# A change to a kernel

A Trainium2 kernel in Tile. Each change is traced through the code before it is run; then its result is given, and at the end why.

## The inputs

From the reference program:

~~~python
D_MODEL = 1024
BATCH = 1
SEQ = 256
DEPTH = 1
HEAD_DIM = 64
N_GROUPS = 4
GROUP_WIDTH = D_MODEL // N_GROUPS
H_FOX = GROUP_WIDTH // HEAD_DIM
H_DIFF = GROUP_WIDTH // HEAD_DIM
DIFF_QK_DIM = HEAD_DIM // 2
H_DSA = GROUP_WIDTH // HEAD_DIM
H_IDX = 4
D_IDX = 64
K_SEL_MAX = 256
CONV_CH = GROUP_WIDTH
CONV_WIDTH = 31
Q_BLOCK = 128
NUM_BUCKETS = 32
MAX_DISTANCE = 128
N_BIAS_HEADS = H_DIFF + H_DSA
N_EXPERTS = 32
TOP_K = 4
D_FF = D_MODEL
SWIGLU_LIMIT = 7.0
SWIGLU_ALPHA = 1.702
FORGET_BIAS_INIT = 4.0
DEEPNORM_ALPHA = (2 * DEPTH) ** 0.25
DEEPNORM_BETA = (8 * DEPTH) ** -0.25
LN_EPS = 1e-5
IN_WIDTHS = (GROUP_WIDTH, GROUP_WIDTH, GROUP_WIDTH, H_FOX,
             GROUP_WIDTH, GROUP_WIDTH, GROUP_WIDTH,
             GROUP_WIDTH, GROUP_WIDTH, GROUP_WIDTH, H_IDX * D_IDX, D_IDX, H_IDX,
             2 * CONV_CH)
N_IN = sum(IN_WIDTHS)
SPLIT_POINTS = tuple(sum(IN_WIDTHS[:i + 1]) for i in range(len(IN_WIDTHS) - 1))
V_SLOTS = (2, 6, 9)
F_SLOT = 3
~~~

The reference program's inputs, by name, type and shape:

~~~text
x: float32 [1, 256, 1024]
rel_bias: float32 [32, 8]
w_in: float32 [1, 1024, 3144]
forget_b: float32 [1, 4]
diff_lambda: float32 [1, 4, 32]
diff_norm_g: float32 [1, 64]
conv_w: float32 [1, 31, 256]
conv_b: float32 [1, 256]
conv_ln_g: float32 [1, 256]
conv_ln_b: float32 [1, 256]
w_out: float32 [1, 1024, 1024]
ln1_g: float32 [1, 1024]
ln1_b: float32 [1, 1024]
router_w: float32 [1, 1024, 32]
router_b: float32 [1, 32]
w_gu: float32 [1, 32, 1024, 2048]
b_gu: float32 [1, 32, 2048]
w_down: float32 [1, 32, 1024, 1024]
b_down: float32 [1, 32, 1024]
ln2_g: float32 [1, 1024]
ln2_b: float32 [1, 1024]
~~~

## The kernel

This version passes the check below.

~~~python
import math
from contextlib import ExitStack
import numpy as np
import concourse.bass as bass
import concourse.tile as tile
from concourse import mybir
from concourse.bass import ds
import concourse._compat as _compat
def _warn_once_fixed(msg, *args, **kwargs):
    pass
_compat.warn_once_per_call_stack = _warn_once_fixed
_compat.log.warn_once_per_call_stack = _warn_once_fixed
try:
    bass.log.warn_once_per_call_stack = _warn_once_fixed
except Exception:
    pass
F32 = mybir.dt.float32
F32R = mybir.dt.float32r
I32 = mybir.dt.int32
AF = mybir.ActivationFunctionType
OP = mybir.AluOpType
AX = mybir.AxisListType
PSUM = bass.MemoryType.PSUM
PE, DVE, ACT, SP = (mybir.EngineType.PE, mybir.EngineType.DVE, mybir.EngineType.Activation,
                    mybir.EngineType.SP)
L, D, E, SLOTS = 256, 1024, 32, 32
ALPHA = 2 ** 0.25
EPS = 1e-5
LAMBDA_INIT = 0.8 - 0.6 * math.exp(0.0)
NEG = -1e30
BIG = 3e38
RING = 16
SLOT = 2048
KEEP = 6
CT = 16
_W = (256, 256, 256, 4, 256, 256, 256, 256, 256, 256, 256, 64, 4, 512)
_N = ("fq", "fk", "fv", "ff", "dq", "dk", "dv", "sq", "sk", "sv", "iq", "ik", "iw", "cu")
_OFF = {n: (sum(_W[:i]), w) for i, (n, w) in enumerate(zip(_N, _W))}
CHUNKS = (("iq",), ("ik", "iw", "ff"), ("cu", 0), ("cu", 1), ("dq",), ("dk",), ("dv",), ("sq",), ("sk",), ("sv",),
          ("fq",), ("fk",), ("fv",))
def _cols(c):
    if len(c) == 2:
        o = _OFF[c[0]][0] + 256 * c[1]
        return [(o, 256)]
    return [_OFF[n] for n in c]
CW = [sum(w for _, w in _cols(c)) for c in CHUNKS]
NWI = len(CHUNKS)
_CONST = [("ident", 128), ("tri", 128), ("ones", 128), ("strict", 128), ("iota", 128), ("causal", 256),
          ("krow", 32), ("kcol", 2), ("sigma", 32), ("rep", 128), ("qmask", 4),
          ("half", 1), ("hmask", 2)]
_PAR = [("fb", 4), ("rb", 32), ("lam", 128), ("dng", 1), ("cw", 62), ("cb", 2), ("clg", 2), ("clb", 2),
        ("g1", 8), ("b1", 8), ("rw", 256)]
PK = {}
_o = 0
for _n, _w in _CONST + _PAR:
    PK[_n] = (_o, _w)
    _o += _w
PKW = _o
SIGMA = [0, 22, 14, 10, 21, 7, 18, 1, 19, 5, 11, 28, 24, 4, 8, 20, 15, 6, 23, 3, 17, 25, 12, 26, 2, 27, 9, 13, 16, 29,
         30, 31]
NPASS = [-(-min(L, 4 * L // max(1, _r)) // 32) for _r in SIGMA]
def _buckets():
    n = np.arange(L)
    nf = np.maximum(n, 1).astype(np.float32)
    large = 16 + (np.log(nf / np.float32(16)) / np.float32(math.log(128 / 16)) * np.float32(16)).astype(np.int32)
    return np.where(n < 16, n, np.minimum(large, 31))
def layout(x, rel_bias, w_in, forget_b, diff_lambda, diff_norm_g, conv_w, conv_b, conv_ln_g, conv_ln_b,
           w_out, ln1_g, ln1_b, router_w, router_b, w_gu, b_gu, w_down, b_down, ln2_g, ln2_b):
    f = np.float32
    A = {}
    A["xt"] = np.ascontiguousarray(x[0].T.reshape(8, 128, L).transpose(1, 0, 2))
    A["xs"] = np.ascontiguousarray(x[0].reshape(2, 128, D).transpose(1, 0, 2))
    for i, c in enumerate(CHUNKS):
        w = np.concatenate([w_in[0][:, o:o + n] for o, n in _cols(c)], axis=1)
        A[f"wi{i}"] = np.ascontiguousarray(w.reshape(8, 128, CW[i]).transpose(1, 0, 2)).reshape(128, 8 * CW[i])
    wo = w_out[0].reshape(4, 2, 128, D)[[1, 2, 3, 0]].transpose(0, 2, 1, 3)
    A["wo"] = np.ascontiguousarray(wo).reshape(4, 128, SLOT)
    we = np.empty((E, 12, 128, SLOT), f)
    we[:, 0:8].reshape(E, 8, 128, 4, 2, 256)[...] = (
        w_gu[0].reshape(E, 8, 128, 4, 256, 2).transpose(0, 1, 2, 3, 5, 4))
    we[:, 8:12].reshape(E, 2, 2, 128, 2, D)[...] = w_down[0].reshape(E, 2, 2, 2, 128, D).transpose(0, 3, 1, 4, 2, 5)
    A["we"] = we
    A["bg"] = np.ascontiguousarray(b_gu[0].reshape(E, 4, 256, 2).transpose(1, 0, 3, 2)).reshape(128, 512)
    A["bd"] = b_down[0]
    A["rows"] = np.stack([np.concatenate([g[0], b[0]]) for g, b in ((ln1_g, ln1_b), (ln2_g, ln2_b))])
    i = np.arange(128)
    P = {}
    P["ident"] = (i[:, None] == i[None]).astype(f)
    P["tri"] = (i[:, None] <= i[None]).astype(f)
    P["strict"] = (i[:, None] < i[None]).astype(f)
    P["iota"] = np.broadcast_to(np.arange(1, 129, dtype=f), (128, 128))
    k = np.arange(L)
    P["causal"] = np.where(k[None] <= i[:, None] + 128, 0.0, NEG).astype(f)
    P["ones"] = np.ones((128, 128), f)
    e = np.arange(E)
    key = np.where(e < 1, 1e5, -e)
    P["krow"] = np.broadcast_to(key, (128, E))
    P["kcol"] = np.stack([key, e], axis=1)[i % E]
    P["sigma"] = np.broadcast_to(SIGMA, (128, E))
    P["rep"] = (i[:, None] % E == i[None] % E).astype(f)
    P["qmask"] = (i[:, None] // 32 == np.arange(4)[None]).astype(f)
    P["half"] = np.full((128, 1), -0.5)
    P["hmask"] = (i[:, None] // 64 == np.arange(2)[None]).astype(f)
    P["fb"] = np.broadcast_to(forget_b, (128, 4))
    P["rb"] = np.broadcast_to(router_b, (128, 32))
    P["lam"] = np.broadcast_to(diff_lambda.reshape(1, 128), (128, 128))
    P["dng"] = np.tile(diff_norm_g[0], 2)[:, None]
    P["cw"] = conv_w[0].T.reshape(2, 128, 31).transpose(1, 0, 2).reshape(128, 62)
    for n, a in (("cb", conv_b), ("clg", conv_ln_g), ("clb", conv_ln_b)):
        P[n] = a[0].reshape(2, 128).T
    P["g1"] = ln1_g[0].reshape(8, 128).T
    P["b1"] = ln1_b[0].reshape(8, 128).T
    P["rw"] = router_w[0].reshape(8, 128, 32).transpose(1, 0, 2).reshape(128, 256)
    A["pk"] = np.ascontiguousarray(np.concatenate([np.asarray(P[n], f) for n, _ in _CONST + _PAR], axis=1))
    dist = i[:, None] + 128 - k[None]
    t5 = rel_bias[_buckets()[np.maximum(dist, 0)]]
    t5 = np.where((dist >= 0)[..., None], t5, f(NEG)).astype(f)
    A["t5"] = np.ascontiguousarray(t5.transpose(0, 2, 1))
    return A
def body(ctx, tc, nc, A, out, dbg=None):
    pk_p = ctx.enter_context(tc.tile_pool(name="pk", bufs=1))
    ring = ctx.enter_context(tc.tile_pool(name="ring", bufs=1))
    ps = ctx.enter_context(tc.tile_pool(name="ps", bufs=1, space=PSUM))
    ctx.enter_context(tc.manual_schedule())
    free_slots = list(range(RING))
    V, S, T, G = nc.vector, nc.scalar, nc.tensor, nc.gpsimd
    def dump(name, t):
        if dbg and name in dbg:
            nc.sync.dma_start(dbg[name], t)
    def bank(tag, shape, name=None):
        return ps.tile(shape, F32, name=name or tag, tag=tag)
    srcs = [(A[f"wi{i}"], 8 * CW[i]) for i in range(NWI)] + [(A["wo"][c], SLOT) for c in range(4)]
    srcs += [(A["we"][0, c], SLOT) for c in range(12)]
    tiles, fixed, where = [], {}, {}
    def slot(name="s", stay=False):
        i = free_slots.pop(0)
        t = fixed.get(i)
        if t is None:
            t = ring.tile([128, SLOT], F32, name=f"{name}{len(where)}", tag=f"w{i}")
            if stay:
                fixed[i] = t
        where[id(t)] = i, t
        return t
    def prefetch(keep, most=32):
        while len(free_slots) > keep and len(tiles) < min(len(srcs), most):
            src, w = srcs[len(tiles)]
            t = slot("w", len(tiles) >= NWI + 4)
            nc.sync.dma_start(t[:, :w], src)
            tiles.append(t)
    def free(*ts, keep=KEEP):
        free_slots.extend(where[id(t)][0] for t in ts)
        prefetch(keep)
    pk = pk_p.tile([128, PKW], F32, name="pkt")
    def par(n):
        o, w = PK[n]
        return pk[:, o:o + w]
    ident = par("ident")
    bg = pk_p.tile([128, 512], F32, name="bg")
    bd = pk_p.tile([32, D], F32, name="bd")
    R1 = pk_p.tile([128, 2, 32], F32, name="R1")
    gates = pk_p.tile([128, 2, 32], F32, name="gates")
    fe = ExitStack()
    fp = fe.enter_context(tc.tile_pool(name="fe", bufs=1))
    fw = fe.enter_context(tc.tile_pool(name="few", bufs=2))
    xt = fp.tile([128, 8, L], F32, name="xt", tag="xt")
    xhl = [slot(), slot()]
    xh, xl = [t.rearrange("p (k n) -> p k n", k=8) for t in xhl]
    t5 = fp.tile([128, 8, L], F32, name="t5", tag="t5")
    nc.sync.dma_start(xt[:, 0:4], A["xt"][:, 0:4])
    prefetch(KEEP, 1)
    nc.sync.dma_start(xt[:, 4:8], A["xt"][:, 4:8])
    prefetch(KEEP, 3)
    nc.sync.dma_start(pk, A["pk"])
    prefetch(KEEP, 6)
    nc.sync.dma_start(t5, A["t5"])
    prefetch(KEEP)
    nc.scalar.dma_start(bg, A["bg"])
    nc.scalar.dma_start(bd, A["bd"])
    def warm(tag, n):
        p = bank(tag, [128, 128], "warm")
        for _ in range(n):
            T.matmul(p, ident, ident, start=True, stop=True)
    def rsqrt(t):
        G.tensor_tensor(t, t, par("half").to_broadcast(list(t.shape)), op=OP.pow)
    def R(t):
        return t.bitcast(F32R)
    def split(hi, lo, src):
        S.activation(R(hi), src, AF.Copy)
        V.tensor_tensor(R(lo), src, hi, op=OP.subtract)
    def mm3(o, l, r, first, last):
        for i, (x, y) in enumerate(((0, 0), (0, 1), (1, 0))):
            T.matmul(o, R(l[x]), R(r[y]), start=first and i == 0, stop=last and i == 2)
    for a in (0, 4):
        split(xh[:, a:a + 4], xl[:, a:a + 4], xt[:, a:a + 4])
    W, hi = {}, {}
    def view(t, c):
        return t[:, :8 * CW[c] if c < NWI else SLOT].rearrange("p (k n) -> p k n", k=8 if c < NWI else 2)
    def prep_hi(c):
        hi[c] = [slot("h")]
        S.activation(R(view(hi[c][0], c)), view(tiles[c], c), AF.Copy)
    def prep_lo(c, eng=V):
        hi[c].append(slot("l"))
        W[c] = [view(t, c) for t in hi[c]]
        eng.tensor_tensor(R(W[c][1]), view(tiles[c], c), W[c][0], op=OP.subtract)
        free(tiles[c], keep=KEEP)
    def prep(c, eng=V):
        prep_hi(c)
        prep_lo(c, eng)
    def done(c, keep=KEEP):
        free(*hi.get(c, [tiles[c]]), keep=keep)
    def projT(c, tag, rows=(128, 128)):
        p = bank(tag, [128, len(rows), L], "pj")
        for b, n in enumerate(rows):
            for k in range(8):
                o = slice(b * 128, b * 128 + n)
                if c in W:
                    mm3(p[:n, b], [w[:, k, o] for w in W[c]], (xh[:, k], xl[:, k]), k == 0, k == 7)
                else:
                    T.matmul(p[:n, b], view(tiles[c], c)[:, k, o], xt[:, k], start=k == 0, stop=k == 7)
        return p
    def projR(c, p, tbs=(0, 1)):
        for tb in tbs:
            s = slice(tb * 128, tb * 128 + 128)
            for k in range(8):
                mm3(p[:, tb], (xh[:, k, s], xl[:, k, s]), [w[:, k] for w in W[c]], k == 0, k == 7)
    def evac(name, p, scale=1.0, tag=None):
        t = fp.tile([128, 2, 256], F32, name=name, tag=tag or name)
        S.activation(t, p, AF.Copy, scale=scale)
        return t
    mx = fp.tile([128, 4, 2, 4], F32, name="mx")
    sm = fp.tile([128, 4, 2, 4], F32, name="sm")
    def soft(gi, qb, srcs_, biases):
        kl = 128 * (qb + 1)
        Pt = fw.tile([128, 4, L], F32, name="Pt", tag="Pt", bufs=3)
        m = mx[:, gi, qb]
        s = sm[:, gi, qb]
        for i in range(4):
            V.tensor_tensor_reduce(Pt[:, i, :kl], srcs_[i], biases[i], 1.0, -BIG, OP.add, OP.max, m[:, i:i + 1])
        V.tensor_scalar(m, m, -1.0, None, op0=OP.mult)
        for i in range(4):
            S.activation(Pt[:, i, :kl], Pt[:, i, :kl], AF.Exp, bias=m[:, i:i + 1], accum_out=s[:, i:i + 1])
        return Pt, s
    def soft64(gi, qb, pp, biasf):
        return soft(gi, qb, [pp(h) for h in range(4)], [biasf(h) for h in range(4)])
    def norm64(Ps, qb):
        kl = 128 * (qb + 1)
        Pt, s = Ps
        V.reciprocal(s, s)
        for h in range(4):
            V.tensor_scalar(Pt[:, h, :kl], Pt[:, h, :kl], s[:, h:h + 1], None, op0=OP.mult)
        return Pt
    def scores64(q, k, qb, tags, extra=None):
        kl = 128 * (qb + 1)
        p = [bank(t, [128, 2, kl], "sc") for t in tags]
        for h in range(4):
            r = slice(64 * (h % 2), 64 * (h % 2) + 64)
            T.matmul(p[h % 2][:, h // 2], q[r, h // 2, qb * 128:qb * 128 + 128], k[r, h // 2, :kl], start=True,
                     stop=extra is None)
            if extra is not None:
                extra(p[h % 2][:, h // 2], h, qb)
        return lambda h: p[h % 2][:, h // 2]
    def transp(P, qb, PT, tags):
        if qb == 0:
            p = bank(tags[0], [128, 4, 128], "tp")
            for h in range(4):
                T.transpose(p[:, h], P[:, h, :128], ident)
            S.activation(PT[:, :, 0], p, AF.Copy)
        else:
            for hp in range(2):
                p = bank(tags[hp], [128, 2, 2, 128], "tp")
                for a in range(2):
                    for kb in range(2):
                        T.transpose(p[:, a, kb], P[:, 2 * hp + a, kb * 128:kb * 128 + 128], ident)
                S.activation(PT[:, 2 * hp:2 * hp + 2, 1:3], p, AF.Copy)
    def pt_tile():
        t = slot()
        return t, t[:, :1536].rearrange("p (h b n) -> p h b n", h=4, b=3)
    def pv(PT, v, tag):
        py = bank(tag, [128, 2, L], "py")
        for h in range(4):
            r = slice(64 * (h % 2), 64 * (h % 2) + 64)
            T.matmul(py[r, h // 2], v[:, 0, 64 * h:64 * h + 64], PT[:, h, 0:2], start=True, stop=False)
            T.matmul(py[r, h // 2, 128:], v[:, 1, 64 * h:64 * h + 64], PT[:, h, 2], start=False, stop=True)
        return py
    p = projT(0, "b0")
    done(0)
    prep(2)
    iq = evac("iq", p, tag="q1")
    p = projT(1, "b1", (72,))
    done(1)
    ik = fp.tile([128, L], F32, name="ik")
    iwT = fp.tile([8, L], F32, name="iwT")
    S.activation(iwT, p[64:72, 0], AF.Copy)
    S.activation(ik[0:64], p[0:64, 0], AF.Copy)
    S.activation(ik[64:128], p[0:64, 0], AF.Copy)
    prep(3)
    pa = projT(2, "b6")
    done(2)
    p = bank("b0", [128, 2, 8], "iw")
    for tb in range(2):
        T.transpose(p[:, tb], iwT[:, tb * 128:tb * 128 + 128], ident[0:8, 0:8])
    p1 = [bank(f"b{2 + a}", [128, 2, L], "is") for a in range(2)]
    p0 = [bank(f"b{4 + a}", [128, 2, 128], "is") for a in range(2)]
    for qb in (1, 0):
        for h in range(4):
            r = slice(64 * (h % 2), 64 * (h % 2) + 64)
            T.matmul((p1 if qb else p0)[h % 2][:, h // 2], iq[r, h // 2, qb * 128:qb * 128 + 128],
                     ik[r, :128 * (qb + 1)], start=True, stop=True)
    prep(4, G)
    iw16 = fp.tile([128, 2, 4], F32, name="iw16")
    lf = fp.tile([128, 2, 4], F32, name="lf")
    V.tensor_scalar(iw16, p[:, :, 0:4], 1.0 / 16, None, op0=OP.mult)
    V.tensor_tensor(lf, p[:, :, 4:8], par("fb")[:, None, :].to_broadcast([128, 2, 4]), op=OP.add)
    rel = pk_p.tile([128, 2, 2, L], F32, name="rel", tag="z")
    rel0 = fp.tile([128, 2, 2, 128], F32, name="rel0", tag="q2")
    for a in range(2):
        S.activation(rel[:, a], p1[a], AF.Relu)
    for a in range(2):
        S.activation(rel0[:, a], p0[a], AF.Relu)
    isc = {}
    for qb, r in ((1, rel), (0, rel0)):
        kl = 128 * (qb + 1)
        sc = fp.tile([128, L], F32, name=f"isc{qb}")[:, :kl]
        mask = par("causal")[:, L - kl:]
        for h in range(4):
            V.scalar_tensor_tensor(sc, r[:, h % 2, h // 2], iw16[:, qb, h:h + 1], mask if h == 0 else sc,
                                   op0=OP.mult, op1=OP.add)
        isc[qb] = sc
    def topk(qb, r0, r1):
        sc = isc[qb]
        for r in range(r0, r1):
            m8 = fw.tile([128, 8], F32, name="m8", tag="m8")
            V.max(m8, sc)
            V.match_replace(sc, m8, sc, -BIG)
        if r1 == 8:
            V.tensor_scalar(sc, sc, -2e38, NEG, op0=OP.is_gt, op1=OP.mult)
    lt = fp.tile([128, 2, 32], F32, name="lt")
    lam4 = par("lam").rearrange("p (a b c) -> p a b c", a=2, b=2)
    V.tensor_tensor(lt, lam4[:, :, 0], lam4[:, :, 1], op=OP.mult)
    ls = fp.tile([128, 2], F32, name="ls")
    V.tensor_reduce(ls, lt, AX.X, OP.add)
    nlf = fp.tile([128, 2, 4], F32, name="nlf")
    V.tensor_scalar(nlf, lf, -1.0, None, op0=OP.mult)
    V.tensor_tensor(lf, lf, nlf, op=OP.min)
    S.activation(ls, ls, AF.Exp)
    S.activation(lf, lf, AF.Exp)
    S.activation(lf, lf, AF.Ln, bias=1.0)
    pg = projT(3, "b7")
    done(3)
    prep(5, G)
    cga = fp.tile([128, 2, 30 + L], F32, name="cga", tag="cga")
    G.memset(cga[:, :, :30], 0.0)
    sg = fp.tile([128, 2, L], F32, name="sg", tag="sg")
    S.activation(sg, pg, AF.Sigmoid)
    V.tensor_tensor(cga[:, :, 30:], pa, sg, op=OP.mult)
    cv = [fp.tile([128, 2, L], F32, name=f"cv{i}") for i in range(2)]
    cw = par("cw").rearrange("p (b j) -> p b j", b=2)
    prod = fp.tile([128, 2, L], F32, name="prod", tag="sg")
    def conv_pool(j0, j1):
        for j in range(j0, j1):
            o = prod if j else cv[0]
            G.tensor_tensor(o, cga[:, :, j:j + L], cw[:, :, j:j + 1].to_broadcast([128, 2, L]), op=OP.mult)
            if j:
                G.tensor_tensor(cv[0], cv[0], prod, op=OP.add)
    def conv_vec(j0, j1):
        for j in range(j0, j1):
            for b in range(2):
                x, w = cga[:, b, j:j + L], cw[:, b, j:j + 1]
                if j == CT:
                    V.tensor_scalar(cv[1][:, b], x, w, par("cb")[:, b:b + 1], op0=OP.mult, op1=OP.add)
                else:
                    V.scalar_tensor_tensor(cv[1][:, b], x, w, cv[1][:, b], op0=OP.mult, op1=OP.add)
    conv_pool(0, CT)
    prep(6)
    V.scalar_tensor_tensor(nlf, nlf, 0.0, lf, op0=OP.max, op1=OP.add)
    nlam = fp.tile([128, 1], F32, name="nlam")
    V.tensor_tensor(nlam, ls[:, 1:2], ls[:, 0:1], op=OP.subtract)
    V.tensor_scalar(nlam, nlam, -LAMBDA_INIT, None, op0=OP.add)
    dng = fp.tile([128, 1], F32, name="dng")
    V.tensor_scalar(dng, par("dng"), 1.0 - LAMBDA_INIT, None, op0=OP.mult)
    prep(7)
    p = projT(4, "b0")
    done(4)
    dq = evac("dq", p, 32 ** -0.5, "q2")
    prep(8)
    topk(1, 0, 4)
    p = projT(5, "b1")
    done(5)
    dk = evac("dk", p, tag="k2")
    def scores_diff(qb):
        kl = 128 * (qb + 1)
        p = [bank(f"b{2 + a}", [128, 2, kl], "ds") for a in range(4)]
        for hp in range(2):
            for a in range(4):
                r = slice(32 * a, 32 * a + 32)
                T.matmul(p[a][:, hp], dq[r, hp, qb * 128:qb * 128 + 128], dk[r, hp, :kl], start=True, stop=True)
        return p
    def soft_diff(ds_, qb, hp):
        kl = 128 * (qb + 1)
        return soft(1 + 2 * hp, qb, [ds_[a][:, hp] for a in range(4)],
                    [t5[:, 2 * hp + a // 2, L - kl:] for a in range(4)])
    Pdt = slot()
    Pd = [Pdt[:, 512 * qb:512 + 1024 * qb].rearrange("p (h n) -> p h n", h=4) for qb in range(2)]
    def norm_diff(Ps, qb, hp):
        kl = 128 * (qb + 1)
        Pt, s = Ps
        V.reciprocal(s, s)
        s2 = s.rearrange("p (h m) -> p h m", m=2)[:, :, 1]
        V.tensor_scalar(s2, s2, nlam, None, op0=OP.mult)
        for j in range(2):
            d = Pd[qb][:, 2 * hp + j]
            V.tensor_scalar(d, Pt[:, 2 * j, :kl], s[:, 2 * j:2 * j + 1], None, op0=OP.mult)
            V.scalar_tensor_tensor(d, Pt[:, 2 * j + 1, :kl], s[:, 2 * j + 1:2 * j + 2], d, op0=OP.mult, op1=OP.add)
    prep(9)
    ds_ = scores_diff(1)
    prep_hi(10)
    p = bank("b0", [128, 2, 256], "pr")
    projR(6, p)
    done(6)
    dv = evac("dv", p)
    d10 = soft_diff(ds_, 1, 0)
    d11 = soft_diff(ds_, 1, 1)
    topk(1, 4, 8)
    topk(0, 0, 8)
    dbias = [fp.tile([128, 4, 128], F32, name="dbias0"), t5[:, 4:8]]
    for qb in (0, 1):
        kl = 128 * (qb + 1)
        for h in range(4):
            G.tensor_tensor(dbias[qb][:, h], t5[:, 4 + h, L - kl:], isc[qb], op=OP.add)
    prep_lo(10)
    p = projT(7, "b1")
    done(7)
    sq = evac("sq", p, 0.125, "q1")
    norm_diff(d10, 1, 0)
    norm_diff(d11, 1, 1)
    prep_hi(11)
    p = projT(8, "b0")
    done(8)
    sk = evac("sk", p)
    ds_ = scores_diff(0)
    d00 = soft_diff(ds_, 0, 0)
    d01 = soft_diff(ds_, 0, 1)
    prep_lo(11)
    p = bank("b1", [128, 2, 256], "pr")
    projR(9, p)
    done(9)
    sv = evac("sv", p, tag="k2")
    prep_hi(12)
    norm_diff(d00, 0, 0)
    f1 = scores64(sq, sk, 1, ("b6", "b7"))
    norm_diff(d01, 0, 1)
    p = projT(10, "b0")
    done(10)
    fq = evac("fq", p, 0.125, "q2")
    f0 = scores64(sq, sk, 0, ("b2", "b3"))
    s1 = soft64(2, 1, f1, lambda h: dbias[1][:, h])
    prep_lo(12)
    s0 = soft64(2, 0, f0, lambda h: dbias[0][:, h])
    p = projT(11, "b1")
    done(11)
    fk = evac("fk", p)
    PTt, PT = pt_tile()
    transp(Pd[1], 1, PT, ("b4", "b5"))
    transp(Pd[0], 0, PT, ("b2",))
    P1 = norm64(s1, 1)
    P0 = norm64(s0, 0)
    prep_hi(13)
    prep_lo(13, G)
    conv_vec(CT, CT + 13)
    p = bank("b0", [128, 2, 256], "pr")
    projR(12, p, (0,))
    py = pv(PT, dv, "b5")
    free(Pdt, PTt)
    y2 = fp.tile([128, 2, L], F32, name="y2", tag="sg")
    S.activation(y2, py, AF.Square)
    projR(12, p, (1,))
    done(12)
    free(*xhl)
    pm = bank("b4", [128, 8], "ms")
    for i in range(4):
        T.matmul(pm[:, 2 * i:2 * i + 2], y2[:, i % 2, i // 2 * 128:i // 2 * 128 + 128], par("hmask"), start=True, stop=True)
    rms = fp.tile([128, 8], F32, name="rms")
    V.tensor_scalar(rms, pm, 1.0 / 64, EPS, op0=OP.mult, op1=OP.add)
    rsqrt(rms)
    fv = evac("fv", p, tag="dv")
    prep_hi(14)
    prep_lo(14, G)
    prep_hi(15)
    prep_lo(15, G)
    tri = par("tri")
    triw = pk[:, PK["tri"][0]:PK["tri"][0] + L]
    def decay(o, h, qb):
        T.matmul(o, nlf[:, 0, h:h + 1].to_broadcast([128, 128]), triw[:, :128 * (qb + 1)], start=False, stop=qb == 0)
        if qb:
            T.matmul(o[:, 128:], nlf[:, 1, h:h + 1].to_broadcast([128, 128]), tri, start=False, stop=True)
    f1 = scores64(fq, fk, 1, ("b2", "b3"), decay)
    rx = fp.tile([128, 8, 64], F32, name="rx", tag="q1")
    S.activation(rx, rms[:, :, None].to_broadcast([128, 8, 64]), AF.Copy)
    PTt, PT = pt_tile()
    transp(P1, 1, PT, ("b6", "b7"))
    transp(P0, 0, PT, ("b1",))
    pm = bank("b0", [128, 2, L], "rs")
    for i in range(4):
        T.matmul(pm[:, i % 2, i // 2 * 128:i // 2 * 128 + 128], rx[:, 2 * i:2 * i + 2].rearrange("p a b -> p (a b)"), ident,
                 start=True, stop=True)
    f0 = scores64(fq, fk, 0, ("b4", "b6"), decay)
    pd = pv(PT, sv, "b7")
    free(PTt)
    S.activation(y2, pm, AF.Copy)
    s1 = soft64(0, 1, f1, lambda h: par("causal"))
    yhl = [slot(), slot()]
    yh, yl = [t.rearrange("p (k n) -> p k n", k=8) for t in yhl]
    V.scalar_tensor_tensor(y2, py, dng, y2, op0=OP.mult, op1=OP.mult)
    split(yh[:, 2:4], yl[:, 2:4], y2)
    s0 = soft64(0, 0, f0, lambda h: par("causal")[:, 128:])
    split(yh[:, 4:6], yl[:, 4:6], pd)
    xs = fp.tile([128, 2, D], F32, name="xs", tag="xt")
    nc.scalar.dma_start(xs, A["xs"])
    mix = [[bank(f"b{t}", [128, 512], "mix") for t in ts] for ts in ((0, 5), (1, 7))]
    def out_proj(c, k0, tbs=(0, 1)):
        w = W[NWI + c]
        for tb in tbs:
            for k in range(2):
                y = [t[:, k0 + k, tb * 128:tb * 128 + 128] for t in (yh, yl)]
                for n in range(2):
                    mm3(mix[tb][n], y, [t[:, k, n * 512:n * 512 + 512] for t in w], c == 0 and k == 0, c == 3 and k == 1)
        if 1 in tbs:
            done(NWI + c, 4)
    conv_vec(CT + 13, 31)
    V.tensor_tensor(cv[0], cv[0], cv[1], op=OP.add)
    F1 = norm64(s1, 1)
    F0 = norm64(s0, 0)
    prep_hi(16)
    out_proj(0, 2)
    rest = slot("res", True)
    res = rest.rearrange("p (j d) -> p j d", j=2)
    nc.sync.dma_start(rest, A["rows"][0:1].to_broadcast([128, SLOT]))
    cz = fp.tile([128, 2, 2, 128], F32, name="cz", tag="q2")
    pc = bank("b6", [128, 2, 2, 128], "pc")
    for tb in range(2):
        for b in range(2):
            T.transpose(pc[:, tb, b], cv[0][:, b, tb * 128:tb * 128 + 128], ident)
    for tb in range(2):
        st = fw.tile([128, 6], F32, name="st", tag="st")
        mv = fw.tile([128, 2], F32, name="mv", tag="mv")
        V.bn_stats(st, pc[:, tb].rearrange("p a b -> p (a b)"))
        V.bn_aggr(mv, st)
        V.tensor_scalar(mv[:, 1:2], mv[:, 1:2], EPS, None, op0=OP.add)
        rsqrt(mv[:, 1:2])
        V.tensor_scalar(cz[:, tb], pc[:, tb], mv[:, 0:1], mv[:, 1:2], op0=OP.subtract, op1=OP.mult)
    prep_lo(16)
    PTt, PT = pt_tile()
    transp(F1, 1, PT, ("b2", "b3"))
    transp(F0, 0, PT, ("b2",))
    out_proj(1, 4, (0,))
    pz = bank("b6", [128, 2, 2, 128], "pz")
    for tb in range(2):
        for b in range(2):
            T.transpose(pz[:, b, tb], cz[:, tb, b], ident)
    cl = fp.tile([128, 2, L], F32, name="cl", tag="k2")
    cs = fp.tile([128, 2, L], F32, name="cs", tag="cga")
    for t, f in ((cl, AF.Identity), (cs, AF.Sigmoid)):
        for b in range(2):
            S.activation(t[:, b], pz[:, b].rearrange("p a b -> p (a b)"), f, bias=par("clb")[:, b:b + 1],
                         scale=par("clg")[:, b:b + 1])
    V.tensor_tensor(cl, cl, cs, op=OP.mult)
    split(yh[:, 6:8], yl[:, 6:8], cl)
    out_proj(1, 4, (1,))
    py = pv(PT, fv, "b4")
    free(PTt)
    split(yh[:, 0:2], yl[:, 0:2], py)
    rwg = fp.tile([128, 2, 8, 32], F32, name="rwg", tag="dv")
    rw = par("rw").rearrange("p (k e) -> p k e", k=8)
    for i, n in enumerate(("g1", "b1")):
        G.tensor_tensor(rwg[:, i], rw, par(n)[:, :, None].to_broadcast([128, 8, 32]), op=OP.mult)
    rsum = fp.tile([128, 2, 32], F32, name="rsum")
    V.tensor_reduce(rsum, rwg.rearrange("p i k e -> p i e k"), AX.X, OP.add)
    p = bank("b6", [128, 2, 32], "pb")
    T.matmul(p, par("ones"), rsum, start=True, stop=True)
    rs = fp.tile([128, 2, 32], F32, name="rsx")
    V.tensor_copy(rs[:, 0], p[:, 0])
    V.tensor_tensor(rs[:, 1], p[:, 1], par("rb"), op=OP.add)
    S.activation(rest, rest, AF.Copy, scale=ALPHA)
    out_proj(2, 6)
    out_proj(3, 0)
    free(*yhl, keep=0)
    def layernorm_stats(v):
        st = pk_p.tile([128, 2, 6], F32, name="lst", tag="lst")
        mv = pk_p.tile([128, 2], F32, name="lmv", tag="lmv", bufs=2)
        for n in range(2):
            V.bn_stats(st[:, n], v[:, n * 512:n * 512 + 512])
        V.bn_aggr(mv, st)
        V.tensor_scalar(mv[:, 1:2], mv[:, 1:2], EPS, None, op0=OP.add)
        rsqrt(mv[:, 1:2])
        return mv
    z = pk_p.tile([128, 2, D], F32, name="z", tag="z")
    zT = fp.tile([128, 8, L], F32, name="zT", tag="t5")
    pl = [bank(t, [128, 32], "pl") for t in ("b4", "b6")]
    lg = pk_p.tile([128, 2, 36], F32, name="lg")
    lr = fp.tile([128, 2, 36], F32, name="lr")
    lb = fp.tile([128, 2, 32], F32, name="lb")
    m8 = pk_p.tile([128, 2, 8], F32, name="rm8")
    m4 = fp.tile([128, 2, 8], F32, name="rm4")
    sel = pk_p.tile([128, 2, 32], F32, name="sel")
    gs = pk_p.tile([128, 2], F32, name="gs")
    nm = pk_p.tile([128, 4], F32, name="nm")
    G.memset(lg[:, :, 32:], BIG)
    G.memset(m4[:, :, 4:], BIG)
    mvs = []
    def residual(tb):
        for n in range(2):
            o = z[:, tb, n * 512:n * 512 + 512]
            V.scalar_tensor_tensor(o, xs[:, tb, n * 512:n * 512 + 512], ALPHA, mix[tb][n], op0=OP.mult, op1=OP.add)
    def z_trans(tb):
        for g in range(2):
            p = bank(f"b{2 + g}", [128, 4, 128], "zt")
            for a in range(4):
                k = 4 * g + a
                T.transpose(p[:, a], z[:, tb, k * 128:k * 128 + 128], ident)
            S.activation(zT[:, 4 * g:4 * g + 4, tb * 128:tb * 128 + 128], p, AF.Copy)
    def logits(tb):
        for k in range(8):
            T.matmul(pl[tb], zT[:, k, tb * 128:tb * 128 + 128], rwg[:, 0, k], start=k == 0, stop=k == 7)
        mv = mvs[tb]
        V.scalar_tensor_tensor(nm[:, tb:tb + 1], mv[:, 0:1], -1.0, mv[:, 1:2], op0=OP.mult, op1=OP.mult)
        V.scalar_tensor_tensor(lb[:, tb], rs[:, 0], nm[:, tb:tb + 1], rs[:, 1], op0=OP.mult, op1=OP.add)
        V.scalar_tensor_tensor(lg[:, tb, :32], pl[tb], mv[:, 1:2], lb[:, tb], op0=OP.mult, op1=OP.add)
        V.max(m8[:, tb], lg[:, tb, :32])
        V.tensor_copy(m4[:, tb, :4], m8[:, tb, :4])
        V.match_replace(lr[:, tb], m4[:, tb], lg[:, tb], -BIG)
        V.tensor_scalar(sel[:, tb], lr[:, tb, :32], -2e38, None, op0=OP.is_lt)
    def normalize(tb):
        V.tensor_scalar(z[:, tb], z[:, tb], mvs[tb][:, 0:1], mvs[tb][:, 1:2], op0=OP.subtract, op1=OP.mult)
    residual(0)
    z_trans(0)
    mvs.append(layernorm_stats(z[:, 0]))
    residual(1)
    z_trans(1)
    mvs.append(layernorm_stats(z[:, 1]))
    warm("b0", 4)
    logits(0)
    normalize(0)
    logits(1)
    warm("b0", 8)
    normalize(1)
    pr = [bank("b6", [128, 32], "pr0"), bank("b7", [128, 32], "pr1")]
    T.matmul(pr[0], par("strict"), sel[:, 0], start=True, stop=True)
    T.matmul(pr[1], par("ones"), sel[:, 0], start=True, stop=False)
    T.matmul(pr[1], par("strict"), sel[:, 1], start=False, stop=True)
    warm("b0", 3)
    for tb in range(2):
        V.scalar_tensor_tensor(R1[:, tb], pr[tb], 1.0, sel[:, tb], op0=OP.add, op1=OP.mult)
    def softmax():
        V.tensor_scalar(nm[:, 2:4], m8[:, :, 0], -1.0, None, op0=OP.mult)
        for tb in range(2):
            S.activation(gates[:, tb], lg[:, tb, :32], AF.Exp, bias=nm[:, 2 + tb:3 + tb])
        V.tensor_tensor(gates, gates, sel, op=OP.mult)
        V.tensor_reduce(gs, gates, AX.X, OP.add)
        V.reciprocal(gs, gs)
        V.tensor_tensor(gates, gates, gs[:, :, None].to_broadcast([128, 2, 32]), op=OP.mult)
    fe.close()
    mo = ctx.enter_context(tc.tile_pool(name="mo", bufs=1))
    mw = ctx.enter_context(tc.tile_pool(name="mw", bufs=2))
    iota = par("iota")
    acc = mo.tile([128, 2, D], F32, name="acc")
    gT = mo.tile([32, L], F32, name="gT")
    sel_q = mo.tile([128, 4, E], F32, name="sel_q")
    Rp = mo.tile([128, 2, E + 1], F32, name="Rp")
    gp = mo.tile([128, 2, E + 1], F32, name="gp")
    cnt = mo.tile([1, E], I32, name="cnt")
    cnt0 = mo.tile([1, 1], I32, name="cnt0")
    eid = mo.tile([1, E], I32, name="eid")
    R1T = mo.tile([32, L], F32, name="R1T")
    kr = mo.tile([32, E], F32, name="kr")
    kc = mo.tile([32, 3], F32, name="kc")
    perm = mo.tile([32, E], F32, name="perm")
    for t in (Rp, gp):
        G.memset(t[:, :, E:], 0.0)
    def order_sort():
        pr_ = bank("b0", [32, E], "kr")
        pc_ = bank("b5", [32, 1], "kc")
        for tb in range(2):
            T.matmul(pr_, par("ones")[:, 0:32], sel[:, tb], start=tb == 0, stop=tb == 1)
        for tb in range(2):
            T.matmul(pc_, sel[:, tb], par("ones")[:, 0:1], start=tb == 0, stop=tb == 1)
        V.scalar_tensor_tensor(kr, pr_, 32.0, par("krow")[0:32], op0=OP.mult, op1=OP.add)
        V.tensor_copy(kc[:, 1:2], pc_)
        V.tensor_copy(cnt0, pc_[0:1])
        V.scalar_tensor_tensor(kc[:, 0:1], kc[:, 1:2], 32.0, par("kcol")[0:32, 0:1], op0=OP.mult, op1=OP.add)
        V.tensor_scalar(perm, kr, kc[:, 0:1], None, op0=OP.is_gt)
        V.tensor_reduce(kc[:, 2:3], perm, AX.X, OP.add)
        V.tensor_scalar(perm, par("sigma")[0:32], kc[:, 2:3], None, op0=OP.is_equal)
    def order_apply():
        for t, col, tag in ((cnt, kc[:, 1:2], "b0"), (eid, par("kcol")[0:32, 1:2], "b5")):
            p = bank(tag, [1, E], "ord")
            T.matmul(p, col, perm, start=True, stop=True)
            V.tensor_copy(t, p)
        p = bank("b1", [128, E], "sq")
        T.matmul(p, par("rep")[0:32], perm, start=True, stop=True)
        V.tensor_tensor(sel_q, p[:, None].to_broadcast([128, 4, E]),
                        par("qmask")[:, :, None].to_broadcast([128, 4, E]), op=OP.mult)
        for src, tT, tag in ((R1, R1T, "b2"), (gates, gT, "b3")):
            p = bank(tag, [32, L], "oT")
            for tb in range(2):
                T.transpose(p[:, tb * 128:tb * 128 + 128], src[:, tb], ident)
            S.activation(tT, p, AF.Copy)
    def order_permute():
        for tT, dst, tag in ((R1T, Rp, "b2"), (gT, gp, "b3")):
            p = bank(tag, [128, 2, E], "oP")
            for tb in range(2):
                T.matmul(p[:, tb], tT[:, tb * 128:tb * 128 + 128], perm, start=True, stop=True)
            V.tensor_copy(dst[:, :, :E], p)
    def gather(P, XG, k0, nk, tag):
        p = bank(tag, [128, nk, XG.shape[2]], "ga")
        for a in range(nk):
            k = k0 + a
            for tb in range(2):
                T.matmul(p[:, a], z[:, tb, k * 128:k * 128 + 128], P[:, tb], start=tb == 0, stop=tb == 1)
        for a in range(nk):
            k = k0 + a
            V.tensor_scalar(XG[:, k], p[:, a], par("g1")[:, k:k + 1], par("b1")[:, k:k + 1], op0=OP.mult, op1=OP.add)
    def bias(gu, e):
        for q in range(4):
            s = sel_q[:, q, e:e + 1] if e else ident[:, 32 * q:32 * q + 1]
            T.matmul(gu[32 * q:32 * q + 32], s.to_broadcast([128, SLOTS]), bg,
                     start=True, stop=False, skip_group_check=True)
    def up(gu, wt, xg, ks):
        for k in ks:
            w = wt[k].rearrange("p (q n) -> p q n", q=4)
            for q in range(4):
                T.matmul(gu[32 * q:32 * q + 32], xg(k), w[:, q], start=False, stop=k == 7, skip_group_check=True)
    def act(gu, h):
        gc = mo.tile([128, 256], F32, name="gc", tag="gc")
        sg = mo.tile([128, 256], F32, name="sg", tag="sgm")
        V.tensor_scalar(gc, gu[:, 0:256], 7.0, None, op0=OP.min)
        S.activation(sg, gc, AF.Sigmoid, scale=1.702)
        V.tensor_scalar(h, gu[:, 256:512], 7.0, -7.0, op0=OP.min, op1=OP.max)
        V.scalar_tensor_tensor(h, h, 1.0, gc, op0=OP.add, op1=OP.mult)
        V.tensor_tensor(h, h, sg, op=OP.mult)
    def h_trans(h, hT, gu):
        p = gu[:, 0:256].rearrange("p (a b) -> p a b", a=2)
        for j in range(2):
            T.transpose(p[:, j], h[:, j * 128:j * 128 + 128], ident)
        S.activation(hT, p, AF.Copy)
    def down(wt, hT, rot, tag):
        y = bank(tag, [128, 256], "y")
        for j in range(2):
            for q in range(4):
                w = wt[8 + 2 * j + q // 2].rearrange("p (c n) -> p c n", c=2)[:, q % 2]
                for n in range(4):
                    o = 32 * ((n + rot) % 4)
                    T.matmul(y[o:o + 32], hT[:, j, 32 * q:32 * q + 32], w[:, n * 256:n * 256 + 256],
                             start=(j == 0 and q == 0), stop=(j == 1 and q == 3), skip_group_check=True)
        return y
    NQ = E // 4
    XGs, PGs = {}, {}
    def start_quad(i):
        e0 = 4 * i + 1
        XGs[i] = mw.tile([128, 8, 4 * SLOTS], F32, name="XG", tag="XG")
        P = mo.tile([128, 2, 4, SLOTS], F32, name="P", tag="P")
        PG = mw.tile([128, 2, 2, 4, SLOTS], F32, name="PG", tag="PG")
        for tb in range(2):
            V.tensor_tensor(P[:, tb], iota[:, None, :SLOTS].to_broadcast([128, 4, SLOTS]),
                            Rp[:, tb, e0:e0 + 4, None].to_broadcast([128, 4, SLOTS]), op=OP.is_equal)
        for tb in range(2):
            for a in range(2):
                V.tensor_tensor(PG[:, tb, a], P[:, tb], gp[:, tb, e0:e0 + 4, None].to_broadcast([128, 4, SLOTS]),
                                op=OP.mult)
        PGs[i] = PG.rearrange("p t r a b -> p t (r a b)")
        return P.rearrange("p t a b -> p t (a b)")
    def pg_trans(PG, pgT, n0):
        p = bank("b5", [128, 4, 128], "pgt")
        for a in range(2):
            s = 32 * ((4 - n0 - a) % 4)
            for tb in range(2):
                T.transpose(p[:, 2 * a + tb], PG[:, tb, s:s + 128], ident)
        S.activation(pgT[:, 2 * n0:2 * n0 + 4], p, AF.Copy)
    def scatter(pgT, ys):
        for tb in range(2):
            for m in range(2):
                p = bank(f"b{1 + 2 * tb + m}", [128, 512], "sc")
                for n in range(2):
                    T.matmul(p[:, n * 256:n * 256 + 256], pgT[:, 2 * (2 * m + n) + tb], ys[:, 2 * m + n],
                             start=True, stop=True)
                o = acc[:, tb, m * 512:m * 512 + 512]
                V.tensor_tensor(o, o, p, op=OP.add)
    ys = mo.tile([128, 4, 256], F32, name="ys")
    G.memset(ys, 0.0)
    def b_down():
        for tb in range(2):
            for n in range(2):
                p = bank(f"b{3 + n}", [128, 512], "gb")
                T.matmul(p, gT[:, tb * 128:tb * 128 + 128], bd[0:32, n * 512:n * 512 + 512], start=True, stop=True)
                o = acc[:, tb, n * 512:n * 512 + 512]
                V.tensor_tensor(o, o, p, op=OP.add)
    GU = tuple(f"b{p}" for p in range(8))
    XGx = [mo.tile([128, 8, 4 * SLOTS], F32, name=f"XGx{b}") for b in range(2)]
    hs = [mo.tile([128, 256], F32, name=f"h{p}") for p in range(2)]
    hTs = [mo.tile([128, 2, 128], F32, name=f"hT{p}") for p in range(8)]
    Px = mo.tile([128, 2, 4, SLOTS], F32, name="Px")
    PGx = mo.tile([128, 2, 2, 4, SLOTS], F32, name="PGx")
    pgTx = XGx[0]
    ysx = XGx[1].rearrange("p (n a) b -> p n (a b)", n=4)
    G.memset(ysx, 0.0)
    def more(n, p):
        return tc.If(n > p * SLOTS, preferred_fallthrough_block=p == 0)
    def batch(e, p):
        return divmod(p - (e > 0), 4)
    def one_hot_x(e, p):
        rank = Rp[:, :, e] if e else R1[:, :, 0]
        for tb in range(2):
            V.tensor_scalar(Px[:, tb].rearrange("p a b -> p (a b)"), iota, float(p * SLOTS), rank[:, tb:tb + 1],
                            op0=OP.add, op1=OP.is_equal)
    def gather_batch(e, p, ks=(0, 4)):
        for k in ks:
            gather(Px.rearrange("p t a b -> p t (a b)"), XGx[batch(e, p)[0]], k, 4, f"b{6 + k // 4}")
    def gather_x(e, n, np_, p):
        if p < np_:
            with more(n, p):
                one_hot_x(e, p)
                gather_batch(e, p)
                gather_x(e, n, np_, p + 4)
    def xg_of(e, p):
        if e and p == 0:
            i, j = divmod(e - 1, 4)
            return lambda k: XGs[i][:, k, SLOTS * j:SLOTS * j + SLOTS]
        i, j = batch(e, p)
        return lambda k: XGx[i][:, k, SLOTS * j:SLOTS * j + SLOTS]
    def up_lo(e, wt, n, np_, gus, p=0):
        gu = bank(GU[p], [128, 512], "gu")
        gus.append(gu)
        bias(gu, e)
        up(gu, wt, xg_of(e, p), range(4))
        if p + 1 < np_:
            with more(n, p + 1):
                up_lo(e, wt, n, np_, gus, p + 1)
    def up_hi(e, wt, n, np_, gus, p=0):
        up(gus[p], wt, xg_of(e, p), range(4, 8))
        if p:
            h_trans(hs[(p - 1) % 2], hTs[p - 1], gus[p - 1])
        act(gus[p], hs[p % 2])
        if p + 1 < np_:
            with more(n, p + 1) as c:
                up_hi(e, wt, n, np_, gus, p + 1)
            with c.Else():
                h_trans(hs[p % 2], hTs[p], gus[p])
        else:
            h_trans(hs[p % 2], hTs[p], gus[p])
    def down_pass(e, wt, p):
        quad = e > 0 and p == 0
        rot = (e - 1) % 4 if quad else batch(e, p)[1]
        y = down(wt, hTs[p], rot, "b7" if quad else GU[p])
        for c in range(4):
            o = 32 * ((c + rot) % 4)
            S.activation((ys if quad else ysx)[o:o + 32, c], y[o:o + 32], AF.Copy)
    def down_batch(e, wt, n, np_, p):
        one_hot_x(e, p)
        gate = gp[:, :, e] if e else gates[:, :, 0]
        for tb in range(2):
            V.tensor_scalar(PGx[:, tb], Px[:, tb, None].to_broadcast([128, 2, 4, SLOTS]), gate[:, tb:tb + 1], None,
                            op0=OP.mult)
        def passes(q):
            down_pass(e, wt, q)
            if q + 1 < min(np_, p + 4):
                with more(n, q + 1):
                    passes(q + 1)
        passes(p)
        if p + 4 < np_:
            with more(n, p + 4):
                scatter_batch()
                down_batch(e, wt, n, np_, p + 4)
    def scatter_batch():
        for n0 in (0, 2):
            pg_trans(PGx.rearrange("p t r a b -> p t (r a b)"), pgTx, n0)
        scatter(pgTx, ysx)
    def down_all(e, wt, n, np_):
        if e:
            down_pass(e, wt, 0)
            if np_ > 1:
                with more(n, 1):
                    down_batch(e, wt, n, np_, 1)
        else:
            down_batch(e, wt, n, np_, 0)
    loads = {0: (None, None, tiles[NWI + 4:])}
    def load(e, part):
        if e == 0 or e >= E:
            return
        if part == 0:
            loads[e] = (nc.values_load(cnt[:, e:e + 1], engines=(SP,), min_val=0, max_val=L),
                        nc.values_load(eid[:, e:e + 1], engines=(SP,), min_val=0, max_val=E - 1), [])
        n, x, wt = loads[e]
        wt += [slot("w", True) for _ in range(4)]
        with more(n, 0):
            for c in range(4 * part, 4 * part + 4):
                nc.sync.dma_start(wt[c], A["we"][ds(x, 1), c].rearrange("o p n -> p (o n)"))
    def count(e, engines):
        return nc.values_load(cnt[:, e:e + 1] if e else cnt0, engines=engines, min_val=0, max_val=L)
    one_hot_x(0, 0)
    order_sort()
    softmax()
    gather_batch(0, 0, (0,))
    order_apply()
    gather_batch(0, 0, (4,))
    order_permute()
    Pn = start_quad(0)
    for tb in range(2):
        G.tensor_tensor(acc[:, tb], z[:, tb], res[:, 0], op=OP.mult)
        G.tensor_tensor(acc[:, tb], acc[:, tb], res[:, 1], op=OP.add)
    free(rest)
    load(1, 0)
    for e in range(E):
        i, j = divmod(e - 1, 4)
        wt = loads[e][2]
        npe = count(e, (PE,))
        n = count(e, (PE, DVE, ACT))
        np_ = NPASS[e]
        gus = []
        gather_x(e, n, np_, 1 if e else 4)
        with more(npe, 0):
            up_lo(e, wt, npe, np_, gus)
        free(*wt[0:4])
        load(e + 1, 1)
        with more(n, 0):
            up_hi(e, wt, n, np_, gus)
        free(*wt[4:8])
        load(e + 1, 2)
        late = np_ > (e > 0) and SIGMA[e] < 4
        with more(n, 0):
            down_all(e, wt, n, np_)
            if np_ > (e > 0) and not late:
                with more(n, int(e > 0)):
                    scatter_batch()
        free(*wt[8:12])
        load(e + 2, 0)
        if late:
            with more(n, int(e > 0)):
                scatter_batch()
        if e == 0:
            for k in range(0, 8, 4):
                gather(Pn, XGs[0], k, 4, f"b{6 + k // 4}")
            continue
        if j == 0:
            if i + 1 < NQ:
                Pn = start_quad(i + 1)
            pgT = mo.tile([128, 8, 128], F32, name="pgT", tag="pgT")
        if j < 2:
            pg_trans(PGs[i], pgT, 2 * j)
        if i + 1 < NQ:
            gather(Pn, XGs[i + 1], 2 * j, 2, "b6")
        if j == 3 or e == E - 1:
            scatter(pgT, ys)
        if e == 2:
            b_down()
    t = slot("rows", True)
    nc.sync.dma_start(t, A["rows"][1:2].to_broadcast([128, SLOT]))
    g2, b2 = [[t[:, o + n * 512:o + n * 512 + 512] for n in range(2)] for o in (0, D)]
    o = z
    def finish(tb):
        cs = [slice(n * 512, n * 512 + 512) for n in range(2)]
        mv = layernorm_stats(acc[:, tb])
        for n in range(2):
            V.scalar_tensor_tensor(o[:, tb, cs[n]], acc[:, tb, cs[n]], mv[:, 0:1], g2[n], op0=OP.subtract, op1=OP.mult)
            V.scalar_tensor_tensor(o[:, tb, cs[n]], o[:, tb, cs[n]], mv[:, 1:2], b2[n], op0=OP.mult, op1=OP.add)
        nc.sync.dma_start(out[0, tb * 128:tb * 128 + 128], o[:, tb])
    for tb in range(2):
        finish(tb)
_OUTS = [((1, L, D), "float32")]
def kernel(**inputs):
    import concourse.bacc as _bacc
    import concourse.tile as _tile
    from concourse.bass_utils import run_bass_kernel_spmd as _run
    arrays = layout(**{n: np.asarray(a) for n, a in inputs.items()})
    nc = _bacc.Bacc("TRN2", target_bir_lowering=False, num_devices=1)
    A = {}
    feed = {}
    for n, a in arrays.items():
        feed[f"in_{n}_dram"] = a
        A[n] = nc.dram_tensor(f"in_{n}_dram", a.shape, mybir.dt.from_np(a.dtype), kind="ExternalInput").ap()
    out = nc.dram_tensor("out_0_dram", _OUTS[0][0], F32, kind="ExternalOutput").ap()
    with _tile.TileContext(nc) as tc:
        with ExitStack() as ctx:
            body(ctx, tc, nc, A, out)
    r = _run(nc, [feed], core_ids=[0])
    return r.results[0]["out_0_dram"]
~~~

## The check

Each version is built for the chip and then run in the instruction-level simulator with its race detector on. The run must end, and the outputs must be finite and agree with the reference within bounds. A version can fail by a data race, a semaphore race, a deadlock, NaN or inf, wrong values, a read of memory that it has not written, or a refusal by the build. The simulator fills memory that was never written with NaN and refuses most reads of bytes that still belong to an earlier tile. Tile gives a tile its slot at its first write; tiles of one tag take their slots in the order in which the code first writes them, while other ready work may be reordered; a deadlock over slots is found when the kernel is built. The race detector takes semaphore waits and drains, with what follows from them, as order. Queue order serves between TensorE's matmuls and transposes, except in the row-tile case below; on another engine it does not order a compute instruction's write after an earlier compute instruction's read, whatever the distance. It also counts as data races, when nothing orders them, two engines on one PSUM bank and 32-partition quadrant, reads included; two matmuls from different row tiles of one tiling mode into one bank and quadrant; and two Pool instructions in which different Q7 cores both read or both write the same 16 partitions, the cores being counted from each operand's start partition. A wait on an engine's compute instruction covers its earlier compute instructions. Most reads of SBUF or PSUM bytes last written under another tensor's name are refused, padding included.

## Change 1, to the kernel above

~~~diff
--- before.py
+++ after.py
@@ -741,7 +741,7 @@
         p = gu[:, 0:256].rearrange("p (a b) -> p a b", a=2)
         for j in range(2):
             T.transpose(p[:, j], h[:, j * 128:j * 128 + 128], ident)
-        S.activation(hT, p, AF.Copy)
+        V.tensor_copy(hT, p)
     def down(wt, hT, rot, tag):
         y = bank(tag, [128, 256], "y")
         for j in range(2):
@@ -842,9 +842,10 @@
         if p + 1 < np_:
             with more(n, p + 1) as c:
                 up_hi(e, wt, n, np_, gus, p + 1)
-            with c.Else():
-                h_trans(hs[p % 2], hTs[p], gus[p])
-        else:
+            if p or e == 0:
+                with c.Else():
+                    h_trans(hs[p % 2], hTs[p], gus[p])
+        elif p:
             h_trans(hs[p % 2], hTs[p], gus[p])
     def down_pass(e, wt, p):
         quad = e > 0 and p == 0
@@ -852,7 +853,7 @@
         y = down(wt, hTs[p], rot, "b7" if quad else GU[p])
         for c in range(4):
             o = 32 * ((c + rot) % 4)
-            S.activation((ys if quad else ysx)[o:o + 32, c], y[o:o + 32], AF.Copy)
+            V.tensor_copy((ys if quad else ysx)[o:o + 32, c], y[o:o + 32])
     def down_batch(e, wt, n, np_, p):
         one_hot_x(e, p)
         gate = gp[:, :, e] if e else gates[:, :, 0]
@@ -873,14 +874,24 @@
         for n0 in (0, 2):
             pg_trans(PGx.rearrange("p t r a b -> p t (r a b)"), pgTx, n0)
         scatter(pgTx, ysx)
-    def down_all(e, wt, n, np_):
-        if e:
+    def down_all(e, wt, n, np_, gus):
+        def one():
+            h_trans(hs[0], hTs[0], gus[0])
             down_pass(e, wt, 0)
-            if np_ > 1:
-                with more(n, 1):
-                    down_batch(e, wt, n, np_, 1)
+        if e == 0:
+            down_batch(e, wt, n, np_, 0)
+        elif np_ > 1:
+            with more(n, 1) as c:
+                down_pass(e, wt, 0)
+                down_batch(e, wt, n, np_, 1)
+                if not late(e):
+                    scatter_batch()
+            with c.Else():
+                one()
         else:
-            down_batch(e, wt, n, np_, 0)
+            one()
+    def late(e):
+        return SIGMA[e] < 4
     loads = {0: (None, None, tiles[NWI + 4:])}
     def load(e, part):
         if e == 0 or e >= E:
@@ -916,6 +927,10 @@
         np_ = NPASS[e]
         gus = []
         gather_x(e, n, np_, 1 if e else 4)
+        if e and j == 0:
+            if i + 1 < NQ:
+                Pn = start_quad(i + 1)
+            pgT = mo.tile([128, 8, 128], F32, name="pgT", tag="pgT")
         with more(npe, 0):
             up_lo(e, wt, npe, np_, gus)
         free(*wt[0:4])
@@ -924,30 +939,21 @@
             up_hi(e, wt, n, np_, gus)
         free(*wt[4:8])
         load(e + 1, 2)
-        late = np_ > (e > 0) and SIGMA[e] < 4
+        if e and j < 2:
+            pg_trans(PGs[i], pgT, 2 * j)
+        if e and i + 1 < NQ:
+            gather(Pn, XGs[i + 1], 2 * j, 2, "b6")
         with more(n, 0):
-            down_all(e, wt, n, np_)
-            if np_ > (e > 0) and not late:
-                with more(n, int(e > 0)):
-                    scatter_batch()
+            down_all(e, wt, n, np_, gus)
         free(*wt[8:12])
         load(e + 2, 0)
-        if late:
+        if late(e):
             with more(n, int(e > 0)):
                 scatter_batch()
         if e == 0:
             for k in range(0, 8, 4):
                 gather(Pn, XGs[0], k, 4, f"b{6 + k // 4}")
-            continue
-        if j == 0:
-            if i + 1 < NQ:
-                Pn = start_quad(i + 1)
-            pgT = mo.tile([128, 8, 128], F32, name="pgT", tag="pgT")
-        if j < 2:
-            pg_trans(PGs[i], pgT, 2 * j)
-        if i + 1 < NQ:
-            gather(Pn, XGs[i + 1], 2 * j, 2, "b6")
-        if j == 3 or e == E - 1:
+        elif j == 3 or e == E - 1:
             scatter(pgT, ys)
         if e == 2:
             b_down()
~~~

### Trace

1. The diff, hunk by hunk.
- `h_trans`: the copy from PSUM `gu[:, 0:256]` to `hT` moves from ScalarE to VectorE.
- `up_hi`: the last-pass `h_trans` is dropped for p = 0 with e > 0, and for p = 0 with `np_` = 1.
- `down_pass`: the four copies from `y` (bank b7 or `GU[p]`) to `ys`/`ysx` move to VectorE.
- `down_all`: takes `gus`; `one()` does the deferred `h_trans(hs[0], hTs[0], gus[0])` and `down_pass(e, wt, 0)`; `scatter_batch` moves into the `more(n, 1)` block; `late` becomes a function.
- Loop: `start_quad(i + 1)` and the `pgT` tile move ahead of `up_lo` (tags XG, PG, P, pgT).
- Loop: `pg_trans` (b5) and `gather` (b6) move between `up_hi` and `down_all`; `continue` becomes `elif`.

2. Constants. `NPASS[e]` = ceil(min(256, 1024 // max(1, SIGMA[e])) / 32). SIGMA 0 and 1 give 8; 2 and 3 give min(256, 512) and min(256, 341), 8; 4 gives 8; 5 gives 204, 7; 22 gives 46, 2; 31 gives 33, 2. So `np_` >= 2 for every e, and the final `else: one()` is never traced. The old `np_ > (e > 0)` was always true, so `late(e)` equals the old `late`: e = 0, 7, 19, 24.

3. Is every `hTs[p]` written once before `down` reads it?
- e = 0, n <= 32: `if p or e == 0` keeps the Else, `hTs[0]` is written in `up_hi`.
- e > 0, 0 < n <= 32: `up_hi` runs `act(gus[0], hs[0])` and no `h_trans`; in `down_all` the `c.Else()` runs `one()`, which writes `hTs[0]` and then reads it.
- e > 0, n > 32: `up_hi` at p = 1 runs `if p: h_trans(hs[0], hTs[0], gus[0])`; `down_all` takes the If arm and `down_pass(e, wt, 0)` finds `hTs[0]` written.
- Last pass p >= 1: Else if p + 1 < `np_`, `elif p:` otherwise; for `np_` = 2, p = 1 the `elif` fires.
All four cases are covered, and no case transposes twice.

4. Does `hs[0]` survive until `one()`? Only `act` writes `hs`, and between `up_hi` and `down_all` stand `free`, `load`, `pg_trans` and `gather`, which write weight slots, `pgT` and `XGs[i + 1]`. `hs[0]` holds expert e's data.

5. Does `gus[0]` keep its bank? `GU[0]` is b0. Its life now ends in `down_all`. Allocations in between: `bank("b5", ...)` in `pg_trans` and `bank(tag, ...)` with "b6" in `gather`. Neither is b0. Inside `down_all` the If arm for e > 0 takes b7 at p = 0, `GU[p]` for p >= 1, b5 and b1 to b4 in `scatter_batch`; `rot`/tag line `"b7" if quad else GU[p]` keeps b0 out. For e = 0 `down_pass` takes b0 again, but `one()` is not called there, so `gus[0]` has its last access in `up_hi`. The next b0 tile for e > 0 is `gu` of expert e + 1, after `down_all`.

6. Do the new b5 and b6 tiles clash with `gus[5]`, `gus[6]`? They exist for `np_` >= 6 and 7 (e = 7, 9, 13 and others). Every access to `gus[p]` with p >= 1 lies in `up_lo` or `up_hi`: `h_trans(..., gus[p - 1])` in the next pass, or the Else/`elif` of the same pass. `up_hi` is closed before `pg_trans` writes b5. `down_pass` then makes fresh tiles under `GU[5]`, `GU[6]`, after the readers of the `pgt` and `ga` tiles, which come earlier in the code. No slot cycle arises.

7. `start_quad` earlier: XG, tag with `bufs=2` from `mw`. Before the loop `XGs[0]`; its first write is the gather at e = 0. e = 1 (i = 0, j = 0): `XGs[1]` is named, first written by `gather(Pn, XGs[1], 0, 2, "b6")` after `up_hi`. e = 5 (i = 1, j = 0): `XGs[2]` needs the slot of `XGs[0]`, last read in `up_hi` of e = 4. Free. e = 2, 3, 4 write k = 2..7, so `XGs[1]` is whole before `xg_of(5, 0)`. e = 29 (i = 7): `i + 1 < NQ` is false, no quad 8; quad 7 was gathered at e = 25..28.

8. P has one slot. The P of quad 0 is last read in the e = 0 gather; quad 1's P is written at the top of e = 1. That P is last read at e = 4 (j = 3), and the next is written at e = 5. `Pn` is rebound before the `gather` of the same trip, so index i + 1 matches.

9. PG, two slots. `PGs[1]` is written at the top of e = 1 while `PGs[0]` is still unread; two live tiles fit. At e = 5 `PGs[2]` needs the slot of `PGs[0]`, last read by `pg_trans` at e = 2. `start_quad` reads `Rp`, `gp`, written in `order_permute` before the loop; for quad 7, `e0:e0 + 4` = 29:33 lies within E + 1 = 33.

10. `pgT`, one slot: first written by `pg_trans(PGs[i], pgT, 0)` at j = 0, rows 0:4, rows 4:8 at j = 1; `scatter(pgT, ys)` reads at j = 3 or e = 31 (i = 7, j = 2). The previous `pgT` was read at the end of trip e - 1. For e = 0, `divmod(-1, 4)` gives j = 3; the guards `if e and ...` and the `if e == 0 ... elif` keep quad code out, and `b_down` still runs at e = 2 only.

11. Scatter count, beside the unchanged `scatter_batch` inside `down_batch`. e = 0: late, `more(n, 0)` after the load, once. e > 0 not late: inside `more(n, 0)` and `more(n, 1)`, after `down_batch`, the same condition and place as before. e > 0 late: `more(n, 1)` after `load(e + 2, 0)`. Between `down_batch` and that scatter nothing writes `PGx` or `ysx`. `pgTx` and `ysx` alias `XGx`, last read in `up_hi`; the moved calls touch `XGs`, not `XGx`.

12. VectorE copies. Both have one PSUM input, fp32, and an fp32 SBUF output; the Trainium skill, "PSUM — Partial Sum Buffer", allows VectorE one tensor input from PSUM. `y[o:o + 32]` and the output start on the same partition, 0, 32, 64 or 96. `hT` is [128, 2, 128], as `p` is. Bank collisions: in the expert loop b0 now sees only TensorE and VectorE, since `act` reads `gu` with `V.tensor_scalar` and `S.activation(sg, gc, ...)` reads SBUF. In `one()` the transposes overwrite `gu[:, 0:256]` after `act`'s reads, which lie in an earlier If block; the transposes also read `h`, whose chain starts from both reads, so Tile's wait on the last `V.tensor_tensor(h, h, sg)` covers them. `y` is read by VectorE alone, and its matmuls are column tiles with K = 128.

13. Registers and engines. `n = count(e, (PE, DVE, ACT))` serves every `more(n, ...)` outside `up_lo` and `load`. `one()` uses PE and DVE; the If arm uses ACT in `pg_trans`. All are in the list. `up_lo` under `npe` is unchanged, and `gus[0]` is written whenever n > 0, the condition that encloses `one()`.

14. Same-engine neighbours. The copies into `ys` follow the VectorE adds of `scatter`, which touch `acc`; the earlier reader of `ys` is TensorE, a cross-engine dependency on the same tile that Tile tracks. The removed ScalarE copies carried no hand-written wait. No SBUF tile is added.

15. Weighing. No fault was found in data flow, tags or banks. The riskiest new access is the TensorE write to `gus[0]` inside the Else of `down_all`: a tile first written in the `more(npe, 0)` block, now touched two blocks later. It is closed by `"b7" if quad else GU[p]` and by b5/b6 being the only banks taken in between, so b0 stays with `gus[0]`. The If without Else in `up_hi` has its complement in `c.Else(): one()` on the same `more(n, 1)`. The forecast is a pass.

Verdict before the run: it passes the check (chance of passing: 85 in 100).

### Result

The version passed the check.

## Why change 1 passed

A near version deadlocked:

~~~text
DeadlockException: Deadlock detected!
Tile y_2172 (needed by I-2173, InstMatmult from kernel.py::752) is waiting for a slot of tag 'b0' of pool 'ps' (bufs=1); all of that tag's slots are held by gu_1744.
If the tiles on a line above must be live at the same time, raise bufs= for their tag or give some of them another tag.
  line 991, in kernel: with _tile.TileContext(nc) as tc:
~~~

From that version to this one:

~~~diff
--- before.py
+++ after.py
@@ -843,5 +843,5 @@
             with more(n, p + 1) as c:
                 up_hi(e, wt, n, np_, gus, p + 1)
-            if p:
+            if p or e == 0:
                 with c.Else():
                     h_trans(hs[p % 2], hTs[p], gus[p])
@@ -878,9 +878,6 @@
         def one():
             h_trans(hs[0], hTs[0], gus[0])
+            down_pass(e, wt, 0)
         if e == 0:
-            with more(n, 1) as c:
-                pass
-            with c.Else():
-                one()
             down_batch(e, wt, n, np_, 0)
         elif np_ > 1:
@@ -892,8 +889,6 @@
             with c.Else():
                 one()
-                down_pass(e, wt, 0)
         else:
             one()
-            down_pass(e, wt, 0)
     def late(e):
         return SIGMA[e] < 4
~~~

For e > 0 the change keeps `gus[0]` alive into `down_all`, so tag b0 (`bufs=1`) stays held there, and any new b0 tile in that block is the risk. `down_pass` picks `"b7" if quad else GU[p]`. For e > 0, p = 0 takes b7 and p >= 1 takes b1 to b7, so `one()` is safe. For e = 0, `quad` is false and p = 0 asks for `GU[0]`, b0.

`if p or e == 0:` keeps that case right. Expert 0 finishes `h_trans` in `up_hi`, and `if e == 0:` calls `down_batch` alone, so `gu` has no access in `down_all`.

The near version had `if p:`, and called `one()` for e = 0 in an Else nested in the same `more(n, 0)` block as `down_batch`. The message shows `y_2172` waiting for a slot of 'b0' held by `gu_1744`. By the code, only expert 0 gives `y` that tag.

The rule comes from the message: two live tiles cannot share a one-slot tag. The last access to `gu` precedes `y` in code order, so the slot is likely freed only when the enclosing If block ends; the message does not state this. The pass is a simulator result; the chip was not run.

The trace in hindsight. Step 5 decided it: it saw that `down_pass` takes b0 again for e = 0 and that `one()` is not called there, the case in which the near version deadlocked. Step 15 ranked the e > 0 write to `gus[0]` as riskiest and left out `if p or e == 0`, the line that, with the removed call of `one()` for e = 0, separates this version from the near one. Steps 5 and 6 assumed, without printed builder lines, when a tile used across If blocks frees its slot. The pass settles that the build accepts `gus[0]` living across three blocks, and the b5 and b6 tiles placed between `up_hi` and `down_all`. Which If arms the inputs reach is not shown.

To carry over. When a change moves the last access of a one-slot PSUM tile into a later If block, list every tile of that tag first written inside that block, for each branch of the tag expression, special first trips included.
